# A change to a kernel

A Trainium2 kernel in raw Bass. Each change is traced through the code before it is run; then its result is given, and at the end why.

## The inputs

From the reference program:

~~~python
D_MODEL = 1024
BATCH = 1
SEQ = 256
DEPTH = 2
HEAD_DIM = 64
ATT_HEADS = D_MODEL // 128
ATT_WIDTH = ATT_HEADS * HEAD_DIM
DILATED_CONFIGS = ((128, 1), (512, 4), (2048, 16))
BLOCK = 128
ROPE_THETA = 10000.0
RWKV_HEAD = 64
RWKV_HEADS = D_MODEL // 128
RWKV_WIDTH = RWKV_HEADS * RWKV_HEAD
DECAY_LORA = 64
AAA_LORA = 64
GATE_LORA = 128
RWKV_COLS = 3 * RWKV_WIDTH + DECAY_LORA + AAA_LORA + GATE_LORA
GMLP_CHUNK = 128
GMLP_GROUPS = 8
GMLP_WIDTH = D_MODEL // 2
GMLP_GROUP_DIM = GMLP_WIDTH // GMLP_GROUPS
N_BRANCH = 3
IN_COLS = 3 * ATT_WIDTH + RWKV_COLS + 2 * GMLP_WIDTH + N_BRANCH * D_MODEL
D_FF = 2816
CONV_WIDTH = 3
RMS_EPS = 1e-6
LN_EPS = 1e-5
GN_EPS = 64e-5
NSA_HEADS = 8
NSA_GROUPS = 2
NSA_HPG = NSA_HEADS // NSA_GROUPS
NSA_DH = 64
CMP_BLOCK = 32
CMP_STRIDE = 16
CMP_HIDDEN = 256
SEL_BLOCK = 64
SEL_TOPN = 16
WINDOW = 512
Q_BLOCK = 64
GLA_HEADS = 4
GLA_DK = 128
GLA_DV = 256
GLA_RANK = 16
GLA_TAU = 16.0
GLA_CHUNK = 64
REL_BUCKETS = 32
EPS = 1e-6
def setup_inputs(seed=0):
    out = dict(first_inputs(seed))
    for name, value in second_inputs(seed + 1).items():
        if name != "x":
            out[name + "_2"] = value
    return out
def setup_inputs(seed=0):
    import zlib
    import numpy as np
    out = dict(_drawn_inputs(seed))
    spreads = {}
    factors = {'rwkv_w_up': 5.965,
     'rwkv_a0': 7.378,
     'rwkv_k_k': 4.948,
     'rwkv_k_a': 3.848,
     'rwkv_gn_w': 6.13,
     'rwkv_gn_b': 8.0,
     'gmlp_ln_g': 8.0,
     'gmlp_ln_b': 44.264,
     'gmlp_b_s': 4.614,
     'ffn_conv_b': 6.586,
     'cmp_pos_k_2': 4.334,
     'gla_a_b_2': 2.988}
    for name, (base, spread) in spreads.items():
        noise = np.random.default_rng([zlib.crc32(name.encode()), seed]).standard_normal(out[name].shape)
        drawn = base * np.exp(spread * noise) if base else spread * noise
        out[name] = __import__('jax').numpy.asarray(drawn.astype(out[name].dtype))
    for name, factor in factors.items():
        out[name] = (out[name] * factor).astype(out[name].dtype)
    return out
~~~

## The kernel

This version passes the check below. Parts that the changes do not touch are left out, as marked.

~~~python
from contextlib import ExitStack, contextmanager
import numpy as np
import concourse.bass as bass
from concourse import mybir
ALU = mybir.AluOpType
ACT = mybir.ActivationFunctionType
AX = mybir.AxisListType
F32 = mybir.dt.float32
F32R = mybir.dt.float32r
P = 128
TOK = 256
NT = TOK // P
D = 1024
KD = D // P
DEPTH = 2
HEADS = 8
DH = 64
WIDTH = HEADS * DH
NB = WIDTH // P
D_FF = 2816
NF = D_FF // P
# ... lines 22 to 28 left out
DECAY = float(np.exp(-0.5))
RMS_EPS, LN_EPS, GN_EPS = 1e-6, 1e-5, 64e-5
NEG = -1e30
SLOTS = 2
# ... lines 33 to 38 stand in the diff
NG = GH * GV // P
CONSTS = ["ident", "blockones", "ones", "strict_up", "incl_up", "strict_lo"] + [f"level{i}" for i in range(6)] + ["lower0", "upper"]
def shape_constants():
    i = np.arange(P)
# ... lines 43 to 62 left out
    tiles = rows.reshape(NT, P, -1).transpose(1, 0, 2)
# ... lines 64 to 67 left out
    onehot = (np.arange(32)[:, None] == bucket[None, ::-1]).astype(np.float32)
# ... lines 69 to 71 left out
        self.sem, self.base = sem, 0
    def at(self, n):
        return self.base + n
class Steps(Signal):
    def __init__(self, sem):
        super().__init__(sem)
        self.moving = 0
# ... lines 79 to 82 left out
    def settle(self, eng):
        eng.wait_ge(self.sem, self.moving + self.base)
# ... lines 85 to 90 left out
    steps.moving = it * per
    yield
    assert steps.base - start == per, (steps.base - start, per)
    steps.moving = 0
# ... lines 95 to 109 left out
class Program:
    def __init__(self, nc, ctx):
        self.nc, self.ctx, self.flags = nc, ctx, {}
        self.chunk = self.group = self.phase = self.chunks = 0
# ... lines 114 to 118 left out
    def sem(self, name):
        return self.ctx.enter_context(self.nc.semaphore(name))
    def sb(self, name, shape, dtype=F32):
        return self.ctx.enter_context(self.nc.sbuf_tensor(name, shape, dtype))
    def flag(self, name):
        if name not in self.flags:
            self.flags[name] = Signal(self.sem(name))
        return self.flags[name]
    def all_flags(self):
        return [self.pe_steps, self.act_steps, self.dve_steps, self.pool_steps] + self.slot_landed + list(self.flags.values())
    def end_layer(self):
# ... lines 130 to 134 left out
        self.chunk = self.group = self.phase = 0
# ... lines 136 to 143 left out
    def _(pe):
        meet(pe)
    @block.scalar
    def _(act):
        meet(act)
    @block.vector
    def _(dve):
        meet(dve)
    @block.gpsimd
    def _(pool):
        meet(pool)
def stream(block, k, weights, n):
    k.chunks = n
    @block.sync
    def _(sp):
        split = k.flag("split_low")
        def one(i, j):
            if not isinstance(i, int) or i >= SLOTS:
                sp.wait_ge(split.sem, i + (1 - SLOTS))
            source = weights[bass.ds(i, 1)].rearrange("a p n -> (a p) n")
            sp.dma_start(k.slots[j % SLOTS][:], source).then_inc(k.slot_landed[j % SLOTS].sem, 16)
        repeat(sp, n, SLOTS, one, peel=SLOTS)
def split_high(act, k, n, parity):
# ... lines 167 to 170 left out
    if not isinstance(n, int) or n >= SLOTS:
        act.wait_ge(k.flag("slot_used").sem, n + (1 - SLOTS))
    k.nc.scalar.activation(k.high[slot][:], k.slots[slot][:], ACT.Copy).then_inc(k.flag("split_high").sem, 1)
def split_low(eng, k, n, parity):
# ... lines 175 to 177 left out
    eng.wait_ge(k.flag("split_high").sem, n + 1)
    eng.tensor_tensor(k.low[slot][:], k.slots[slot][:], k.high[slot][:].bitcast(F32),
                      ALU.subtract).then_inc(k.flag("split_low").sem, 1)
def slot_wait(pe, k, n, parity, shape):
    pe.wait_ge(k.flag("split_low").sem, n + 1)
    view = lambda s: s[:, :].rearrange("p (k n) -> p k n", k=shape)
    return view(k.high[parity % SLOTS]), view(k.low[parity % SLOTS])
def split_product(k, out, lhsT, rhs, start, stop):
    (lh, ll), (rh, rl) = lhsT, rhs
    nc_matmul(k, out, lh, rh, start, False)
    nc_matmul(k, out, lh, rl, False, False)
    return nc_matmul(k, out, ll, rh, False, stop)
# ... lines 190 to 198 left out
def product(block, k, kind, width, groups, ktiles=KD, moving=None, stationary=None,
            act=None, dve=None, dve_per=0, unroll=2, low="vector"):
    per = ktiles // 4 if kind == "token" else 1
    first, group0 = k.chunk, k.group
    used = k.flag("slot_used")
# ... lines 204 to 207 left out
    def _(pe):
        def step(i, j):
            ps = k.pair[(group0 + j) % 2]
            bank_wait(pe, k, i, evac)
            for h in range(per):
                wh, wl = slot_wait(pe, k, i * per + (first + h), first + j * per + h, nk)
                if kind == "token":
                    for kt in range(4):
                        for t in range(NT):
                            last = kt == 3 and h == per - 1
                            ins = split_product(k, ps[:, t, 0:width], stationary(4 * h + kt, t, i),
                                                (wh[:, kt, :], wl[:, kt, :]), kt == 0 and h == 0, last)
                else:
# ... lines 221 to 227 stand in the diff
    def program(eng, fn, s, split, st, per_steps):
        def read_out(i, j):
            eng.wait_ge(used.sem, i * per + (first + per))
            fn(i, j, k.pair[(group0 + j) % 2]).then_inc(s.sem, 1)
# ... lines 232 to 242 left out
    def _(eng):
        program(eng, act, k.flag("act_evac"), split_high, None, 0)
    @block.vector
    def _(eng):
        if dve or low == "vector":
            program(eng, dve, k.flag("dve_evac"), split_low if low == "vector" else None, k.dve_steps, dve_per)
    @block.gpsimd
    def _(eng):
        if low == "gpsimd":
            program(eng, None, None, split_low, None, 0)
    k.chunk += per * groups
    k.group += groups
def nc_matmul(k, out, lhsT, rhs, start, stop):
    return k.nc.tensor.matmul(out, lhsT, rhs, start=start, stop=stop)
# ... lines 257 to 261 left out
def ffn(block, k, add, conv=None):
    first, group0, n = k.chunk, k.group, NF // 2
    assert n % 2 == 1
    used, hidden = k.flag("slot_used"), k.flag("hidden_ready")
    act_evac, dve_evac = k.flag("act_evac"), k.flag("dve_evac")
# ... lines 267 to 272 left out
    def _(pe):
# ... lines 274 to 276 left out
        def down(i, j, parity):
            pe.wait_ge(hidden.sem, i + hidden.at(1))
            n_ = i * 3 + (first + 4) if not (isinstance(i, int) and i == n - 1) else first + 3 * n - 1
            wh, wl = slot_wait(pe, k, n_, parity, 2)
            for kk in range(2):
                for t in range(NT):
                    tok = slice(kk * TOK + t * P, kk * TOK + (t + 1) * P)
                    hh, hl = k.hid_high[:, j % 2, tok], k.hid_low[:, j % 2, tok]
                    for half in range(2):
                        cols = slice(half * 512, (half + 1) * 512)
# ... lines 287 to 289 left out
            ins.then_inc(used.sem, 1)
        def step(i, j):
            ps = k.pair[(group0 + j) % 2]
            if not isinstance(i, int) or i >= 2:
                pe.wait_ge(hidden.sem, i + hidden.at(-1))
            for h in range(2):
                wh, wl = slot_wait(pe, k, a_at(i) + h, a_at(j) + h, 8)
                for b in range(2):
                    for kt in range(8):
                        cols = slice(b * P, (b + 1) * P)
                        ins = split_product(k, ps[:, h, b * TOK:(b + 1) * TOK], (wh[:, kt, cols], wl[:, kt, cols]),
                                            k.h_parts(kt), kt == 0, kt == 7)
                ins.then_inc(used.sem, 1)
# ... lines 303 to 307 left out
    def _(act):
        def step(i, j):
# ... lines 310 to 316 left out
            else:
                act.wait_ge(used.sem, a_at(i) + 1)
                if not isinstance(i, int) or i >= 2:
                    act.wait_ge(hidden.sem, i + hidden.at(-1))
                nc.scalar.activation(y, k.pair[(group0 + j) % 2][:, 0, :], ACT.Silu).then_inc(activated.sem, 1)
# ... lines 322 to 324 left out
    def _(dve):
        def step(i, j):
            ps = k.pair[(group0 + j) % 2]
# ... lines 328 to 360 left out
        for half in range(2):
# ... lines 362 to 367 left out
def turn(block, k, src, ntiles, dst=None):
# ... lines 369 to 374 left out
    bank = lambda n: k.bank[4 + n][:, :].rearrange("p (b t) -> p b t", b=4)
# ... lines 376 to 380 left out
                ins = nc.tensor.transpose(k.bank[4 + n][:, i * P:(i + 1) * P], src[:, t, c:c + P], k.c("ident"))
# ... lines 382 to 403 left out
def operand(block, k, src, half, free):
    high, low, used = k.flag("operand_high"), k.flag("operand_low"), k.flag("slot_used")
    part = lambda x: x[:, 4 * half:4 * half + 4, :]
    @block.scalar
    def _(act):
        act.wait_ge(used.sem, free)
        k.nc.scalar.copy(part(k.h_high), src).then_inc(high.sem, 1)
    @block.vector
    def _(dve):
        dve.wait_ge(high.sem, high.at(1))
        k.nc.vector.tensor_tensor(part(k.h_low), src, part(k.h_high).bitcast(F32), ALU.subtract).then_inc(low.sem, 1)
    @block.tensor
    def _(pe):
        pe.wait_ge(low.sem, low.at(1))
    high.base += 1
    low.base += 1
def rms_norm(block, k, gain, shift=None, eps=RMS_EPS):
# ... lines 421 to 448 left out
        self.tile, self.size, self.at = tile, size, 0
# ... lines 450 to 468 left out
    S = a.take(HEADS, NT, TOK)
# ... lines 470 to 476 left out
        src = qkv[:, t, 0:2 * WIDTH].rearrange("p (h x d) -> p x h d", h=16, x=2)
        dst = rot[:, t, :].rearrange("p (h x d) -> p x h d", h=16, x=2)
# ... lines 479 to 487 left out
    def _(dve):
        rotate(nc.vector.tensor_tensor, k.dve_steps, dve, 0)
    @block.gpsimd
    def _(pool):
        rotate(nc.gpsimd.tensor_tensor, k.pool_steps, pool, 1)
# ... lines 493 to 504 left out
    def out(act, b):
        act.wait_ge(mixed.sem, mixed.at(2 * b + 2))
        nc.scalar.copy(yT[:, b, :], k.bank[4 + b % 2][:, 0:TOK]).then_inc(yread.sem, 1)
# ... lines 508 to 582 left out
    a.at = mark
# ... lines 584 to 590 left out
                ins = nc.tensor.transpose(k.bank[4 + t][:, b * P:(b + 1) * P], src[:, b, t * P:(t + 1) * P], k.c("ident"))
            ins.then_inc(turned.sem, 1)
    @block.scalar
    def _(act):
        for t in range(NT):
            act.wait_ge(turned.sem, turned.at(t + 1))
            nc.scalar.copy(dst[:, t, :], k.bank[4 + t][:, :]).then_inc(read.sem, 1)
# ... lines 598 to 708 left out
            v.tensor_tensor(wide8(Z), wide8(Z), over("ident"), ALU.add)
            v.tensor_tensor(wide8(X), wide8(X), over("ident"), ALU.add).then_inc(masked.sem, 1)
# ... lines 711 to 769 left out
    AR, BT, KT, g, bonus, Btok, Ktok, Vtok, y, S, W, U, ends = keep
    T2, T3, T4, small = scratch
# ... lines 772 to 782 left out
    def _(pool):
        nc.gpsimd.tensor_tensor(diff[:, 0:7, 1:TOK], zT[:, 0:7, 0:TOK - 1], zT[:, 0:7, 1:TOK], ALU.subtract)
        nc.gpsimd.tensor_scalar(diff[:, 0:7, 0:1], zT[:, 0:7, 0:1], -1.0, None, ALU.mult)
    @block.vector
    def _(dve):
        v.tensor_tensor(diff[:, 7:NZ, 1:TOK], zT[:, 7:NZ, 0:TOK - 1], zT[:, 7:NZ, 1:TOK], ALU.subtract)
        v.tensor_scalar(diff[:, 7:NZ, 0:1], zT[:, 7:NZ, 0:1], -1.0, None, ALU.mult)
    phase_end(block, k)
    @block.vector
    def _(dve):
        for b in list(range(12, NZ)) + list(range(12)):
            v.scalar_tensor_tensor(zT[:, b, :], diff[:, b, :], k.col["mu"][:, b:b + 1], zT[:, b, :], ALU.mult, ALU.add)
    phase_end(block, k)
    @block.scalar
    def _(act):
        nc.scalar.activation(th[0:64, :], zT[0:64, 12, :], ACT.Tanh)
        nc.scalar.activation(sgx, zT[:, 13, :], ACT.Sigmoid)
# ... lines 800 to 811 left out
    def _(act):
        nc.scalar.activation(T0f, big[0], ACT.Sigmoid)
        for b in range(NB):
            nc.scalar.activation(T1[:, b, :], four(1)[:, b, :], ACT.Sigmoid, bias=blk("a0", b))
    @block.vector
    def _(dve):
        v.tensor_copy(g, big[2])
        for b in range(NB):
            steps.did(v.tensor_scalar(T5[:, b, :], K[:, b, :], blk("k_k", b), None, ALU.mult))
# ... lines 821 to 837 left out
    def _(pe):
        for half in range(2):
            nc_matmul(k, big[2][:, half * 512:(half + 1) * 512], k.c("blockones"),
                      diff[:, 2 * half:2 * half + 2, :].rearrange("p b t -> p (b t)"), True, True)
    @block.scalar
    def _(act):
        nc.scalar.activation(T2, four(0), ACT.Exp, scale=-DECAY)
        nc.scalar.activation(T3, four(0), ACT.Exp, scale=DECAY)
        nc.scalar.activation(T4, four(1), ACT.Exp, scale=-DECAY)
    @block.vector
    def _(dve):
        steps.did(v.tensor_tensor(T0, R, K, ALU.mult))
        steps.settle(dve)
        for b in range(NB):
            v.tensor_scalar(T0[:, b, :], T0[:, b, :], blk("r_k", b), None, ALU.mult)
    phase_end(block, k)
    @block.tensor
    def _(pe):
        for half in range(2):
            nc_matmul(k, big[3][:, half * 512:(half + 1) * 512], k.c("blockones"), T0f[:, half * 512:(half + 1) * 512],
                      True, True)
    @block.scalar
    def _(act):
        nc.scalar.activation(diff[:, 4:8, :], four(2), ACT.Sqrt)
    @block.gpsimd
    def _(pool):
        nc.gpsimd.tensor_copy(ends, T2[:, :, CHUNK - 1:TOK:CHUNK])
        nc.gpsimd.tensor_tensor(AR[:, :, 1, :], R, T2, ALU.mult)
        nc.gpsimd.tensor_tensor(KT, K, T3, ALU.mult)
# ... lines 867 to 881 left out
    for src, dst in ((BT, Btok), (KT, Ktok), (V, Vtok)):
        turn_back(block, k, src, dst)
    @block.vector
    def _(dve):
        v.memset(S[:, 0], 0.0)
# ... lines 887 to 891 left out
        def _(pe):
            for half in range(2):
                nc_matmul(k, big[0][:, half * 512:(half + 1) * 512], k.c("blockones"), x[:, half * 512:(half + 1) * 512],
                          True, True)
# ... lines 896 to 898 left out
    def _(dve):
        steps.did(v.scalar_tensor_tensor(y, big[0], -1.0 / DH, y, ALU.mult, ALU.add))
        steps.settle(dve)
        v.tensor_tensor(T0f, y, y, ALU.mult)
# ... lines 903 to 905 left out
    def _(dve):
        v.tensor_scalar(T0f, big[0], 1.0 / DH, GN_EPS, ALU.mult, ALU.add)
    phase_end(block, k)
    @block.scalar
    def _(act):
        nc.scalar.activation(T0f, T0f, ACT.Sqrt)
# ... lines 912 to 933 left out
    def _(pool):
        nc.gpsimd.tensor_tensor(w_s.rearrange("p (g i) -> p g i", g=HEADS), w_s.rearrange("p (g i) -> p g i", g=HEADS),
                                k.c("upper").unsqueeze(1).to_broadcast([P, HEADS, P]), ALU.mult)
# ... lines 937 to 947 left out
    def _(act):
        for t in range(NT):
            nc.scalar.activation(k.xn[:, t, 0:WIDTH], vv(t), ACT.Square, accum_out=k.stat[:, t:t + 1])
    phase_end(block, k)
    @block.vector
    def _(dve):
        v.tensor_scalar(k.stat[:, 2:4], k.stat[:, 0:2], 1.0 / WIDTH, LN_EPS, ALU.mult, ALU.add)
    phase_end(block, k)
    @block.scalar
    def _(act):
        nc.scalar.activation(k.stat[:, 4:6], k.stat[:, 2:4], ACT.Sqrt)
# ... lines 959 to 987 left out
    def tiles(m):
        return m.reshape(-1, P, m.shape[1]).transpose(1, 0, 2).reshape(P, SLOT)
    def token(m, kt=4):
# ... lines 991 to 998 left out
    token, channel, ffn = chunk_arrays()
# ... lines 1000 to 1009 left out
    cols = [col(v["c"][0]), col(v["rwkv_mu"][l]), col(v["rwkv_a0"][l]), col(v["rwkv_k_k"][l]), col(v["rwkv_k_a"][l]),
            col(v["rwkv_r_k"][l].reshape(-1)), col(v["rwkv_gn_w"][l]), col(v["rwkv_gn_b"][l]),
            col(v["ffn_conv_w"][l].reshape(-1)), col(v["ffn_conv_b"][l]), v["gmlp_b_s"][l].T]
# ... lines 1013 to 1015 left out
    spread = [v["norm_mix"][l], v["norm_ffn"][l], v["gmlp_ln_g"][l], v["gmlp_ln_b"][l]]
    return [np.concatenate(cols, 1), np.concatenate(wide, 1), np.concatenate(rows), np.concatenate(spread)]
def columns(tile, sizes):
    out, at = {}, 0
# ... lines 1020 to 1026 left out
    used, summed, copied, c_ready = k.flag("ada_used"), k.flag("ada_summed"), k.flag("ada_copied"), k.flag("c_ready")
    groups = 3
    both = lambda g: [k.big[2 * (g % 2) + half] for half in range(2)]
# ... lines 1030 to 1052 left out
        pe.wait_ge(k.flag("small_landed").sem, k.flag("small_landed").base)
# ... lines 1054 to 1076 left out
def first_layer(block, k, A, l):
    nc = k.nc
    a = k.arena
    a.at = 0
# ... lines 1081 to 1083 left out
    small = k.flag("small_landed")
    rowb = a.take(6 * D)
    cact, spread = a.take(KD), a.take(2 * D)
    parts = lambda kt, t: (k.h_high[:, kt, t * P:(t + 1) * P], k.h_low[:, kt, t * P:(t + 1) * P])
    tok = lambda kt, t, i: parts(kt, t)
    row = lambda name: A[name][bass.ds(l, 1)]
# ... lines 1090 to 1093 left out
        for dst, src in ((rowb[0:1, :], row("rows1")[:, 0:6 * D]), (k.w0[0:1, :], row("rows1")[:, 6 * D:6 * D + WIDTH]),
                         (spread, row("spread1")[:, 0:2 * D].partition_broadcast(P).rearrange("p a n -> p (a n)"))):
# ... lines 1096 to 1103 left out
    def _(act):
        split_high(act, k, 0, 0)
# ... lines 1106 to 1117 left out
    a.at = body
# ... lines 1119 to 1125 left out
    a.at = body
# ... lines 1127 to 1132 left out
    S, W, U, ends = a.take(2, NB, 64), a.take(WIDTH), a.take(WIDTH), a.take(NB, NCH)
# ... lines 1134 to 1139 left out
    def _(act):
        act.dma_start(lora, row("wide1")[:, :, 0:2 * WIDTH].rearrange("a p n -> (a p) n")).then_inc(small.sem, 16)
# ... lines 1142 to 1145 left out
    def _(pe):
        pe.wait_ge(small.sem, small.base)
    phase_end(block, k)
    rwkv(block, k, zT, lora, scratch, (AR, BT, KT, g, bonus, Btok, Ktok, Vtok, y, S, W, U, ends), yT[:, NB:2 * NB, :])
    a.at = body
# ... lines 1151 to 1153 left out
    def _(act):
        act.dma_start(k.ln, row("spread1")[:, 2 * D:2 * D + 2 * WIDTH].partition_broadcast(P).rearrange("p a n -> p (a n)")
                      ).then_inc(small.sem, 16)
        act.dma_start(w_s, row("wide1")[:, :, 2 * WIDTH:].rearrange("a p n -> (a p) n")).then_inc(small.sem, 16)
        act.wait_ge(small.sem, small.base + 32)
    small.base += 32
    both = token_out_dyn
# ... lines 1161 to 1164 left out
    a.at = body
    gates = a.take(NT, 3 * D)
# ... lines 1167 to 1183 left out
    def _(dve):
        merge(nc.vector.tensor_tensor, k.dve_steps, dve, 0)
    @block.gpsimd
    def _(pool):
        merge(nc.gpsimd.tensor_tensor, k.pool_steps, pool, 1)
# ... lines 1189 to 1196 left out
    a.at = body
# ... lines 1198 to 1201 left out
def gated_add(k, i, ps, gate):
    cols = slice(i * 512, (i + 1) * 512)
# ... lines 1204 to 1207 left out
        ins = k.nc.vector.tensor_tensor(k.x[:, t, cols], k.x[:, t, cols], k.xn[:, t, cols], ALU.add)
# ... lines 1209 to 1211 left out
def second_stream(v, l):
    token, channel, ffn = chunk_arrays()
    w = v["w_in_2"][l]
    out = ffn(v["ffn1_w_gate_2"][l], v["ffn1_w_up_2"][l], v["ffn1_w_down_2"][l])
    out += channel(w[:, :S_GA]) + token(v["cmp_k_w1_2"][l], 8) + token(v["cmp_v_w1_2"][l], 8)
    out += channel(w[:, S_QB:S_VB]) + token(w[:, S_VB:S_AL]) + token(w[:, S_RB:])
# ... lines 1218 to 1317 stand in the diff
    def _(dve):
        for n, name in enumerate(("pos_k", "pos_v")):
            for g in range(2):
                tokens = pairs[:, n, g, :].rearrange("p (c q) -> p q c", q=8)
# ... lines 1322 to 1327 left out
    parts = [x[:, :, :].rearrange("p a n -> p (a n)")[:, 0:size] for x in (k.hid_high, k.hid_low)]
    bh, bl = (x.rearrange("p (n q c) -> p n q c", n=2, q=16) for x in parts)
    @block.scalar
    def _(act):
        nc.scalar.copy(parts[0], whole)
    phase_end(block, k)
    @block.vector
    def _(dve):
        v.tensor_tensor(parts[1], whole, parts[0].bitcast(F32), ALU.subtract)
    phase_end(block, k)
    @block.tensor
    def _(pe):
        for n in range(2):
# ... lines 1341 to 1351 stand in the diff
        for c in range(first + 1, first + 5):
            split_high(act, k, c, c)
    @block.vector
    def _(dve):
        for c in range(first + 1, first + 5):
            split_low(dve, k, c, c)
    k.chunk += 4
    phase_end(block, k)
# ... lines 1360 to 1367 stand in the diff
        for hb in range(2):
            nc_matmul(k, k.bank[4][0:64, 0:2 * NC], k.col2["w2_k"][:, hb * DH:(hb + 1) * DH], hid[:, 0, hb, :], hb == 0, hb == 1)
        for g in range(2):
            for hb in range(2):
# ... lines 1372 to 1375 left out
    def _(dve):
        for half in range(2):
            v.tensor_copy(keysT[half * 64:half * 64 + 64, 0:2 * NC], k.bank[4][0:64, 0:2 * NC])
        v.tensor_copy(values[0:NC, :], k.bank[5][0:NC, 0:2 * DH])
    phase_end(block, k)
    a.at = mark
def nsa(block, k, qT, keysT, valuesT, kc, vc, gates, oT):
# ... lines 1383 to 1385 left out
    S = a.take(HEADS, NT, 2 * TOK)
# ... lines 1387 to 1395 left out
    def _(pe):
        for u, (h, t) in enumerate(units):
# ... lines 1398 to 1400 left out
            q = qT[p0:p0 + 64, h // 2, t * P:(t + 1) * P]
            for b in range(2):
                nc_matmul(k, k.bank[4 + u % 2][:, b * TOK:b * TOK + n], q, keysT[b][p0:p0 + 64, g, 0:n], True, True)
            nc_matmul(k, k.bank[6 + u % 2][:, 0:NC], q, kc[p0:p0 + 64, g * NC:(g + 1) * NC], True,
# ... lines 1405 to 1410 stand in the diff
                n = (t + 1) * P
                dve.wait_ge(scored.sem, scored.at(u + 1))
                v.tensor_tensor(SS(h, t), k.bank[4 + u % 2][:, :].rearrange("p (b s) -> p b s", b=2)[:, :, 0:n],
                                k.bias[:, h, t, 0:n].unsqueeze(1).to_broadcast([P, 2, n]), ALU.add).then_inc(took.sem, 1)
                v.tensor_tensor(C[:, h, t, 0:NC], k.bank[6 + u % 2][:, 0:NC], k.bias[:, h, t, 31:TOK:16],
                                ALU.add).then_inc(took.sem, 1)
            if u >= 1:
# ... lines 1418 to 1420 left out
                v.tensor_reduce(mx[:, t, h, 0:1], C[:, h, t, 0:NC], AX.X, ALU.max, negate=True).then_inc(maxed.sem, 1)
# ... lines 1422 to 1433 left out
    def _(dve):
        k.dve_steps.did(v.reciprocal(k.rec[:, 0:48], k.tot[:, 0:48]))
        k.dve_steps.settle(dve)
        v.tensor_tensor(k.rec[:, 0:48], k.rec[:, 0:48], gates, ALU.mult)
# ... lines 1438 to 1441 left out
    base = lambda h: 4 * (h % 2)
    def mix(pe, h):
# ... lines 1444 to 1453 left out
        nc_matmul(k, o, vc[0:NC, g], CT[0:NC, h % 2, :], False, True).then_inc(mixed.sem, 1)
# ... lines 1455 to 1467 left out
                ins = nc.tensor.transpose(k.bank[base(h) + 2][0:NC, t * P:(t + 1) * P], C[:, h, t, 0:NC], k.c("ident"))
# ... lines 1469 to 1472 left out
    def out(act, b):
        act.wait_ge(mixed.sem, mixed.at(2 * b + 2))
        nc.scalar.copy(oT[:, b, :], k.bank[3 + 4 * (b % 2)][:, 0:TOK]).then_inc(yread.sem, 1)
    @block.scalar
    def _(act):
# ... lines 1478 to 1482 left out
        for h in range(HEADS):
# ... lines 1484 to 1488 left out
            nc.scalar.copy(PT[:, h % 2, 0, :], k.bank[base(h)][:, 0:384]).then_inc(pread[0].sem, 1)
# ... lines 1490 to 1493 left out
    def _(dve):
# ... lines 1495 to 1501 left out
        for h in range(HEADS):
# ... lines 1503 to 1508 left out
            v.tensor_copy(CT[0:NC, h % 2, :], k.bank[base(h) + 2][0:NC, 0:TOK]).then_inc(pread[1].sem, 1)
# ... lines 1510 to 1512 left out
    a.at = mark
# ... lines 1514 to 1523 left out
    S, ends = a.take(2, GH, GV), a.take(GH, NCH)
# ... lines 1525 to 1539 left out
        nc.scalar.activation(ex, ex, ACT.Ln, bias=1.0)
    phase_end(block, k)
    @block.vector
    def _(dve):
        v.scalar_tensor_tensor(la, big[0], 0.0, ex, ALU.min, ALU.subtract)
# ... lines 1545 to 1553 left out
    def _(dve):
        v.tensor_copy(B, flat4(big[0]))
    phase_end(block, k)
    @block.vector
    def _(dve):
        last = chunks(B)[:, :, :, CHUNK - 1:CHUNK]
        for h in range(GH):
            v.tensor_tensor(chunks(ks)[:, h], last[:, h].to_broadcast([P, NCH, CHUNK]), chunks(B)[:, h], ALU.subtract)
    @block.scalar
    def _(act):
        nc.scalar.activation(qd, flat4(big[0]), ACT.Exp, scale=1.0 / 16)
        nc.scalar.activation(ki, flat4(big[0]), ACT.Exp, scale=-1.0 / 16)
        nc.scalar.activation(ends, B[:, :, CHUNK - 1:TOK:CHUNK], ACT.Exp, scale=1.0 / 16)
    phase_end(block, k)
    @block.scalar
    def _(act):
        nc.scalar.activation(ks, ks, ACT.Exp, scale=1.0 / 16)
    @block.vector
    def _(dve):
        v.tensor_tensor(qd, qd, qT, ALU.mult)
        v.tensor_tensor(ki, ki, kT, ALU.mult)
    phase_end(block, k)
    @block.vector
    def _(dve):
        v.tensor_tensor(ks, ks, kT, ALU.mult)
        v.memset(S[:, 0], 0.0)
    @block.tensor
    def _(pe):
        for n in range(NT * GH):
            h, t = n % GH, slice((n // GH) * P, (n // GH + 1) * P)
            nc_matmul(k, big[1][:, n * P:(n + 1) * P], ki[:, h, t], qd[:, h, t], True, True)
    phase_end(block, k)
    @block.vector
    def _(dve):
        v.tensor_tensor(AT, big[1].rearrange("p (n t) -> p n t", t=P),
                        k.c("incl_up").unsqueeze(1).to_broadcast([P, NT * GH, P]), ALU.mult)
# ... lines 1590 to 1604 left out
        def _(dve):
            for h in range(GH):
                v.scalar_tensor_tensor(nxt[:, h, :], now[:, h, :], ends[:, h, c:c + 1],
                                       big[1][:, h * GV:(h + 1) * GV], ALU.mult, ALU.add)
        @block.scalar
        def _(act):
            nc.scalar.copy(o[rows, t, :], big[0][rows, :])
# ... lines 1612 to 1621 left out
    def _(dve):
        v.tensor_scalar(k.tot[:, 0:8], ss, 1.0 / GV, RMS_EPS, ALU.mult, ALU.add)
    phase_end(block, k)
    @block.scalar
    def _(act):
        nc.scalar.activation(k.rec[:, 0:8], k.tot[:, 0:8], ACT.Sqrt)
# ... lines 1628 to 1643 left out
    a.at = mark
def second_layer(block, k, A, l):
    nc = k.nc
    a = k.arena
    a.at = HEADS * NT * TOK
    small = k.flag("small_landed")
    row = lambda name: A[name][bass.ds(l, 1)]
    tok = lambda kt, t, i: parts(kt, t)
    cols = a.take(sum(SECOND_COLS.values()))
    k.col2 = columns(cols, SECOND_COLS)
    out_norm, k.a_w2 = a.take(D), a.take(WIDTH)
    body = a.at
    gain_landed = k.flag("gain_landed")
    parts = lambda kt, t: (k.h_high[:, kt, t * P:(t + 1) * P], k.h_low[:, kt, t * P:(t + 1) * P])
    stream(block, k, A["stream2"][bass.ds(l, 1)].rearrange("a c p n -> (a c) p n"), 105)
# ... lines 1659 to 1680 stand in the diff
            def _(act):
                act.dma_start(k.spread[:], row("spread2")[:, (n + 1) * D:(n + 2) * D].partition_broadcast(P).rearrange(
                    "p a n -> p (a n)")).then_inc(gain_landed.sem, 16)
# ... lines 1684 to 1689 stand in the diff
        ffn(block, k, lambda dve, half, ps: scaled_add(k, half, ps, 0.5))
        phase_end(block, k)
    feed_forward(0)
    a.at = body
# ... lines 1694 to 1704 stand in the diff
                                                      scale=DH ** -0.5))
    def split_pairs(i, j, ps):
        for n in range(2):
            for g in range(2):
                for par in range(2):
                    ins = nc.scalar.copy(pairs[par * 64:par * 64 + 64, n, g, :],
# ... lines 1711 to 1735 stand in the diff
    qb, kb, vb, rb = a.take(GH, TOK), a.take(GH, TOK), a.take(NT, GH * GV), a.take(NT, GH * GV)
    for dst, scale in ((qb, P ** -0.5), (kb, 1.0)):
        product(block, k, "channel", 256, 2, moving=k.h_parts, unroll=4,
# ... lines 1739 to 1746 left out
    a.at = mixers
# ... lines 1748 to 1760 left out
    def _(dve):
        nc.vector.tensor_tensor(gm[:, 0, 0:D], gm[:, 0, 0:D], gm[:, 0, D:2 * D], ALU.add)
    @block.gpsimd
    def _(pool):
        nc.gpsimd.tensor_tensor(gm[:, 1, 0:D], gm[:, 1, 0:D], gm[:, 1, D:2 * D], ALU.add)
# ... lines 1766 to 1773 left out
    def out(i, j, ps):
        for t in range(NT):
            ins = op(dst[:, t, bass.ds(i * 512, 512)], ps[:, t, :])
        return ins
    return out
def scaled_add(k, i, ps, factor):
    cols = slice(i * 512, (i + 1) * 512)
    for t in range(NT):
        ins = k.nc.vector.scalar_tensor_tensor(k.x[:, t, cols], ps[:, t, :], factor, k.x[:, t, cols], ALU.mult, ALU.add)
    return ins
def build(nc, A, O, dump=None):
    with ExitStack() as ctx:
# ... lines 1786 to 1793 left out
        k.hid_high, k.hid_low = k.sb("hid_high", [P, 2, 512], F32R), k.sb("hid_low", [P, 2, 512], F32R)
        k.high = [k.sb(f"high{i}", [P, SLOT], F32R) for i in range(SLOTS)]
        k.low = [k.sb(f"low{i}", [P, SLOT], F32R) for i in range(SLOTS)]
        k.h_parts = lambda kt: (k.h_high[:, kt, :], k.h_low[:, kt, :])
# ... lines 1798 to 1801 left out
        k.w0, k.spread = k.sb("w0", [1, WIDTH]), k.sb("spread", [P, D])
        k.arena = Arena(k.sb("arena", [P, 25200]), 25200)
        k.xn = k.sb("xn", [P, NT, D])
        banks = [ctx.enter_context(nc.psum_tensor(f"pair{i}", [P, 2, 512], F32)) for i in range(4)]
        k.pair, k.acc = banks[0:2], banks[2:4]
        k.big = [b[:].rearrange("p a n -> p (a n)") for b in banks]
# ... lines 1808 to 1826 stand in the diff
                             ).then_inc(small.sem, 16)
            @block.vector
            def _(dve):
                dve.wait_ge(small.sem, 16)
# ... lines 1831 to 1842 stand in the diff
                second_layer(block, k, A, l)
            k.end_layer()
        stored = ctx.enter_context(nc.semaphore("stored"))
        with nc.Block() as block:
            final_norm(block, "final_norm_2")
            @block.sync
            def _(sp):
                sp.wait_ge(k.flag("phase_arrived").sem, 4 * k.phase)
                sp.dma_start(O["out"].rearrange("a (t p) n -> p (a t) n", p=P), k.xn[:]).then_inc(stored, 16)
                sp.wait_ge(stored, 16)
def host_arrays(v):
# ... lines 1854 to 1860 stand in the diff
    out["stream2"] = f(np.stack([second_stream(v, l) for l in range(DEPTH)]))
    for name, parts in zip(("cols2", "a_w2", "rows2", "spread2"), zip(*[second_small(v, l) for l in range(DEPTH)])):
        out[name] = f(np.stack(parts))
# ... lines 1864 to 1869 left out
def kernel(**inputs):
# ... lines 1871 to 1874 left out
    A = {n[3:]: nc.dram_tensor(n, a.shape, mybir.dt.from_np(a.dtype), kind="ExternalInput").ap() for n, a in arrays.items()}
# ... lines 1876 to 1878 left out
~~~

## The check

Each version is built for the chip and then run in the instruction-level simulator with its race detector on. The run must end, and the outputs must be finite and agree with the reference within bounds. A version can fail by a data race, a semaphore race, a deadlock, NaN or inf, wrong values, a read of memory that it has not written, or a refusal by the build. The simulator fills memory that was never written with NaN and refuses most reads of bytes that still belong to an earlier tile. The race detector takes semaphore waits and drains, with what follows from them, as order. Queue order serves between TensorE's matmuls and transposes, except in the row-tile case below; on another engine it does not order a compute instruction's write after an earlier compute instruction's read, whatever the distance. It also counts as data races, when nothing orders them, two engines on one PSUM bank and 32-partition quadrant, reads included; two matmuls from different row tiles of one tiling mode into one bank and quadrant; and two Pool instructions in which different Q7 cores both read or both write the same 16 partitions, the cores being counted from each operand's start partition. A wait on an engine's compute instruction covers its earlier compute instructions. Most reads of SBUF or PSUM bytes last written under another tensor's name are refused, padding included.

## Change 1, to the kernel above

~~~diff
--- before.py
+++ after.py
@@ -33,6 +33,7 @@
 ADA_SLOTS = 3
 SLOT = 2048
 NC = 15
+GATE_AT, SMALL = 32, 56
 S_KV, S_GA, S_QB = 512, 1280, 1304
 S_KB, S_VB, S_AL, S_RB, S_GM = 1816, 2328, 3352, 3368, 4392
 GH, GV = 4, 256
@@ -221,7 +222,8 @@
                     for b in range(width // P):
                         for kt in range(8):
                             cols = slice(b * P, (b + 1) * P)
-                            ins = split_product(k, ps[:, 0, b * TOK:(b + 1) * TOK], (wh[:, kt, cols], wl[:, kt, cols]),
+                            o = ps[:, b, 0:TOK] if act and dve else ps[:, 0, b * TOK:(b + 1) * TOK]
+                            ins = split_product(k, o, (wh[:, kt, cols], wl[:, kt, cols]),
                                                 moving(kt), kt == 0, kt == 7)
                 ins.then_inc(used.sem, 1)
         repeat(pe, groups, unroll, step, peel=peel)
@@ -1218,100 +1220,64 @@
     out += token(v["w_branch_nsa_2"][l]) + token(v["w_branch_gla_2"][l]) + token(v["w_out_2"][l])
     out += ffn(v["ffn2_w_gate_2"][l], v["ffn2_w_up_2"][l], v["ffn2_w_down_2"][l])
     return np.stack(out)
-SECOND_COLS = {"pos_k": 16, "pos_v": 16, "w_small": KD * 40, "w2_k": 2 * DH, "w2_v": 2 * DH}
+SECOND_COLS = {"pos_k": 16, "pos_v": 16, "w_small": KD * SMALL, "w2_k": 2 * DH, "w2_v": 2 * DH}
 def second_small(v, l):
     pos = lambda p: p.reshape(16, 2, DH).transpose(1, 2, 0).reshape(P, 16)
     tiles = lambda m: m.reshape(-1, P, m.shape[1]).transpose(1, 0, 2).reshape(P, -1)
     w = v["w_in_2"][l]
     cols = [pos(v["cmp_pos_k_2"][l]), pos(v["cmp_pos_v_2"][l]),
-            tiles(np.concatenate([w[:, S_GA:S_QB], w[:, S_AL:S_RB]], 1)), tiles(v["cmp_k_w2_2"][l]),
+            tiles(np.concatenate([w[:, S_AL:S_RB], np.zeros((D, GATE_AT - 16), np.float32), w[:, S_GA:S_QB]], 1)), tiles(v["cmp_k_w2_2"][l]),
             tiles(v["cmp_v_w2_2"][l])]
     rows = [v["gla_a_b_2"][l]]
     spread = [v["ffn1_norm_2"][l], v["mix_norm_2"][l], v["ffn2_norm_2"][l], v["gla_out_norm_2"][l]]
     return [np.concatenate(cols, 1), v["gla_a_w2_2"][l], np.concatenate(rows), np.concatenate(spread)]
-def distance_bias(block, k, A, nc):
+def distance_lines(block, k, A, nc):
     a = k.arena
     a.at = 0
-    k.bias = a.take(HEADS, NT, TOK)
     table, onehot, cols, line = a.take(HEADS), a.take(TOK), a.take(HEADS, P), a.take(HEADS, 512)
-    loaded, v = k.flag("small_landed"), nc.vector
-    pitch = HEADS * 512
+    loaded, v = k.flag("table_landed"), nc.vector
+    @block.vector
+    def _(dve):
+        dve.wait_ge(loaded.sem, 32)
+        for h in range(HEADS):
+            v.tensor_scalar(cols[0:32, h, :], k.c("ones")[0:32, :], table[0:32, h:h + 1], None, ALU.mult)
+        v.memset(line[:, :, TOK:512], NEG)
+    phase_end(block, k)
+    @block.tensor
+    def _(pe):
+        for h in range(HEADS):
+            nc_matmul(k, k.bank[h][:, 0:TOK], cols[0:32, h, :], onehot[0:32, :], True, True)
+    phase_end(block, k)
+    @block.vector
+    def _(dve):
+        for h in range(HEADS):
+            v.tensor_copy(line[:, h, 0:TOK], k.bank[h][:, 0:TOK])
+    phase_end(block, k)
     @block.sync
     def _(sp):
         sp.dma_start(table[0:32, :], A["rel_table"]).then_inc(loaded.sem, 16)
         sp.dma_start(onehot[0:32, :], A["c_onehot"]).then_inc(loaded.sem, 16)
-    @block.vector
-    def _(dve):
-        dve.wait_ge(loaded.sem, loaded.at(32))
-        for h in range(HEADS):
-            v.tensor_scalar(cols[0:32, h, :], k.c("ones")[0:32, :], table[0:32, h:h + 1], None, ALU.mult)
-        v.memset(line[:, :, TOK:512], NEG)
-    phase_end(block, k)
-    @block.tensor
-    def _(pe):
-        for h in range(HEADS):
-            nc_matmul(k, k.bank[h][:, 0:TOK], cols[0:32, h, :], onehot[0:32, :], True, True)
-    phase_end(block, k)
-    @block.vector
-    def _(dve):
-        for h in range(HEADS):
-            v.tensor_copy(line[:, h, 0:TOK], k.bank[h][:, 0:TOK])
-    phase_end(block, k)
-    @block.sync
-    def _(sp):
-        flat = k.lines.rearrange("(p n) -> p n", n=pitch)
+        flat = k.lines.rearrange("(p n) -> p n", n=HEADS * 512)
         sp.wait_ge(k.flag("phase_arrived").sem, 4 * k.phase)
         sp.dma_start(flat[0:P, :].rearrange("p (h n) -> p h n", h=HEADS), line).then_inc(loaded.sem, 16)
-        sp.wait_ge(loaded.sem, loaded.at(48))
+        sp.wait_ge(loaded.sem, 48)
+def distance_bias(block, k):
+    k.arena.at = 0
+    k.bias = k.arena.take(HEADS, NT, TOK)
+    pitch = HEADS * 512
+    @block.scalar
+    def _(act):
         for t in range(NT):
             c = TOK - 1 - t * P
             skewed = k.lines[c:c + P * (pitch - 1)].rearrange("(p n) -> p n", n=pitch - 1)
             for h in range(HEADS):
-                sp.dma_start(k.bias[:, h, t, :], skewed[:, h * 512:h * 512 + TOK]).then_inc(loaded.sem, 16)
-        sp.wait_ge(loaded.sem, loaded.at(48 + 16 * NT * HEADS))
-    loaded.base += 48 + 16 * NT * HEADS
-def keys_values(block, k, keys, values):
-    first, group0 = k.chunk, k.group
-    nc = k.nc
-    used, act_evac, dve_evac = k.flag("slot_used"), k.flag("act_evac"), k.flag("dve_evac")
-    ps = k.pair[group0 % 2]
-    @block.tensor
-    def _(pe):
-        for s in (act_evac, dve_evac):
-            if s.base > 0:
-                pe.wait_ge(s.sem, s.base)
-        wh, wl = slot_wait(pe, k, first, first, 8)
-        for kt in range(8):
-            split_product(k, ps[:, 0, 0:TOK], (wh[:, kt, 0:P], wl[:, kt, 0:P]), k.h_parts(kt), kt == 0, kt == 7)
-        for t in range(NT):
-            for kt in range(8):
-                x = tuple(h[:, t * P:(t + 1) * P] for h in k.h_parts(kt))
-                ins = split_product(k, ps[:, 1, t * P:(t + 1) * P], x, (wh[:, kt, P:2 * P], wl[:, kt, P:2 * P]),
-                                    kt == 0, kt == 7)
-        ins.then_inc(used.sem, 1)
-    @block.scalar
-    def _(act):
-        split_high(act, k, first + 1, first + 1)
-        act.wait_ge(used.sem, first + 1)
-        for g in range(2):
-            for half in range(2):
-                ins = nc.scalar.copy(keys[half * 64:half * 64 + 64, g, :], ps[g * 64:g * 64 + 64, 0, 0:TOK])
-        ins.then_inc(act_evac.sem, 1)
-    @block.vector
-    def _(dve):
-        split_low(dve, k, first + 1, first + 1)
-        dve.wait_ge(used.sem, first + 1)
-        nc.vector.tensor_copy(values, ps[:, 1, 0:TOK].rearrange("p (t n) -> p t n", t=NT)).then_inc(dve_evac.sem, 1)
-    act_evac.base += 1
-    dve_evac.base += 1
-    k.chunk += 1
-    k.group += 1
+                act.dma_start(k.bias[:, h, t, :], skewed[:, h * 512:h * 512 + TOK]).then_inc(k.bias_landed, 16)
 def compress(block, k, pairs, keysT, values):
     nc, v = k.nc, k.nc.vector
     a = k.arena
     mark = a.at
     blocks = a.take(2, 16, 2, NC)
-    hid = a.take(2, 2, 2 * NC)
+    hid, hid_tok = a.take(2, 2, 2 * NC), a.take(2, 2 * P)
     first = k.chunk
     used = k.flag("slot_used")
     @block.vector
@@ -1341,11 +1307,10 @@
             for h in range(2):
                 c = first + 2 * n + h
                 wh, wl = slot_wait(pe, k, c, c, 8)
-                for hb in range(2):
-                    for kt in range(8):
-                        cols, q = slice(hb * P, (hb + 1) * P), 8 * h + kt
-                        ins = split_product(k, k.bank[4 + 2 * n + hb][:, 0:2 * NC], (wh[:, kt, cols], wl[:, kt, cols]),
-                                            (bh[:, n, q, :], bl[:, n, q, :]), q == 0, q == 15)
+                for kt in range(8):
+                    q = 8 * h + kt
+                    ins = split_product(k, k.bank[4 + n][0:2 * NC, 0:2 * P], (bh[:, n, q, :], bl[:, n, q, :]),
+                                        (wh[:, kt, :], wl[:, kt, :]), q == 0, q == 15)
                 ins.then_inc(used.sem, 1)
     @block.scalar
     def _(act):
@@ -1360,8 +1325,19 @@
     @block.scalar
     def _(act):
         for n in range(2):
+            nc.scalar.activation(hid_tok[0:2 * NC, n, :], k.bank[4 + n][0:2 * NC, 0:2 * P], ACT.Silu)
+    phase_end(block, k)
+    @block.tensor
+    def _(pe):
+        for n in range(2):
             for hb in range(2):
-                nc.scalar.activation(hid[:, n, hb, :], k.bank[4 + 2 * n + hb][:, 0:2 * NC], ACT.Silu)
+                at = (2 * n + hb) * 2 * NC
+                nc.tensor.transpose(k.bank[7][:, at:at + 2 * NC], hid_tok[0:2 * NC, n, hb * P:(hb + 1) * P],
+                                    k.c("ident")[0:2 * NC, 0:2 * NC])
+    phase_end(block, k)
+    @block.vector
+    def _(dve):
+        v.tensor_copy(hid.rearrange("p n b c -> p (n b c)"), k.bank[7][:, 0:8 * NC])
     phase_end(block, k)
     @block.tensor
     def _(pe):
@@ -1405,6 +1381,7 @@
                       True).then_inc(scored.sem, 1)
     @block.vector
     def _(dve):
+        dve.wait_ge(k.bias_landed, 16 * NT * HEADS)
         for u in range(len(units) + 1):
             if u < len(units):
                 h, t = units[u]
@@ -1659,22 +1636,16 @@
     @block.scalar
     def _(act):
         spread = row("spread2").partition_broadcast(P).rearrange("p a n -> p (a n)")
-        for dst, src in ((k.spread[:], spread[:, 0:D]), (cols, row("cols2").rearrange("a p n -> (a p) n")),
+        act.dma_start(k.spread[:], spread[:, 0:D]).then_inc(gain_landed.sem, 16)
+        for dst, src in ((cols, row("cols2").rearrange("a p n -> (a p) n")),
                          (k.a_w2[0:16, :], row("a_w2").rearrange("a p n -> (a p) n")), (k.w0[0:1, :], row("rows2")),
                          (out_norm, spread[:, 3 * D:4 * D])):
             act.dma_start(dst, src).then_inc(small.sem, 16)
-        split_high(act, k, 0, 0)
-        act.wait_ge(small.sem, 80)
-    @block.vector
-    def _(dve):
-        split_low(dve, k, 0, 0)
-    small.base += 80
-    phase_end(block, k)
+    small.base += 64
     def norm(n):
         @block.vector
         def _(dve):
-            if n:
-                dve.wait_ge(gain_landed.sem, 16 * n)
+            dve.wait_ge(gain_landed.sem, 16 * (n + 1))
         rms_norm(block, k, k.spread[:])
         if n < 2:
             @block.scalar
@@ -1684,6 +1655,13 @@
     def feed_forward(n):
         a.at = body
         norm(n)
+        if n == 0:
+            @block.scalar
+            def _(act):
+                split_high(act, k, 0, 0)
+            @block.vector
+            def _(dve):
+                split_low(dve, k, 0, 0)
         turn(block, k, k.xn, KD)
         phase_end(block, k)
         k.ffn_act = a.take(2, 512)
@@ -1694,11 +1672,22 @@
     oT, obT = a.take(NB, TOK), a.take(NG, TOK)
     alT = a.take(TOK)
     mixers = a.at
+    small_high, small_low = (x[:, :, :].rearrange("p a n -> p (a n)")[:, 0:KD * SMALL].rearrange("p (k n) -> p k n", k=KD)
+                             for x in (k.hid_high, k.hid_low))
+    w_small = k.col2["w_small"].rearrange("p (k n) -> p k n", k=KD)
+    @block.scalar
+    def _(act):
+        act.wait_ge(small.sem, small.at(0))
+        nc.scalar.copy(small_high, w_small)
     norm(1)
+    @block.vector
+    def _(dve):
+        nc.vector.tensor_tensor(small_low, w_small, small_high.bitcast(F32), ALU.subtract)
     turn(block, k, k.xn, KD)
     phase_end(block, k)
     qT, pairs, keys, values = a.take(NB, TOK), a.take(2, 2, P), a.take(2, 2, TOK), a.take(2, NT, P)
     gates, kc, vc = a.take(NT * 24), a.take(32), a.take(2 * DH)
+    valuesT, gatesT = a.take(2, TOK), a.take(TOK)
     flat = lambda x: x.rearrange("p b t -> p (b t)")
     product(block, k, "channel", 256, 2, moving=k.h_parts, unroll=4,
             act=lambda i, j, ps: nc.scalar.activation(flat(qT[:, 2 * i:2 * i + 2, :]), ps[:, 0, :], ACT.Copy,
@@ -1711,25 +1700,45 @@
                                          ps[g * 64:g * 64 + 64, 0, n * TOK + par:(n + 1) * TOK:2])
         return ins
     product(block, k, "channel", 256, 1, moving=k.h_parts, act=split_pairs)
+    def both_halves(dst):
+        def out(i, j, ps):
+            for g in range(2):
+                for half in range(2):
+                    ins = nc.scalar.copy(dst[half * 64:half * 64 + 64, g, :], ps[g * 64:g * 64 + 64, 0, 0:TOK])
+            return ins
+        return out
     for n in range(2):
-        keys_values(block, k, keys[:, n], values[:, n])
-    wsm = k.col2["w_small"].rearrange("p (k n) -> p k n", k=KD)
-    @block.tensor
-    def _(pe):
-        for t in range(NT):
-            for kt in range(KD):
-                for n, x in enumerate(parts(kt, t)):
-                    nc_matmul(k, k.bank[4][:, t * 24:(t + 1) * 24], x.bitcast(F32), wsm[:, kt, 0:24], kt + n == 0,
-                              kt == KD - 1 and n == 1)
+        product(block, k, "channel", 256, 1, moving=k.h_parts, act=both_halves(keys[:, n]),
+                dve=lambda i, j, ps, n=n: nc.vector.tensor_copy(valuesT[:, n, :], ps[:, 1, 0:TOK]))
+    @block.tensor
+    def _(pe):
         for kt in range(KD):
-            for n, x in enumerate(k.h_parts(kt)):
-                nc_matmul(k, k.bank[5][0:16, 0:TOK], wsm[:, kt, 24:40], x.bitcast(F32), kt + n == 0,
-                          kt == KD - 1 and n == 1)
-    phase_end(block, k)
-    @block.scalar
-    def _(act):
-        nc.scalar.activation(gates, k.bank[4][:, 0:48], ACT.Sigmoid)
-        nc.scalar.copy(alT[0:16, :], k.bank[5][0:16, 0:TOK])
+            ins = split_product(k, k.bank[4][0:SMALL, 0:TOK], (small_high[:, kt, :], small_low[:, kt, :]), k.h_parts(kt),
+                                kt == 0, kt == KD - 1)
+    phase_end(block, k)
+    @block.tensor
+    def _(pe):
+        for n in range(2):
+            for t in range(NT):
+                nc.tensor.transpose(k.bank[5][:, (2 * n + t) * P:(2 * n + t + 1) * P], valuesT[:, n, t * P:(t + 1) * P],
+                                    k.c("ident"))
+    @block.scalar
+    def _(act):
+        nc.scalar.activation(gatesT[GATE_AT:SMALL, :], k.bank[4][GATE_AT:SMALL, 0:TOK], ACT.Sigmoid)
+        nc.scalar.copy(alT[0:16, :], k.bank[4][0:16, 0:TOK])
+    phase_end(block, k)
+    @block.tensor
+    def _(pe):
+        for t in range(NT):
+            nc_matmul(k, k.bank[6][:, t * 24:(t + 1) * 24], gatesT[GATE_AT:SMALL, t * P:(t + 1) * P],
+                      k.c("ident")[GATE_AT:SMALL, GATE_AT:SMALL], True, True)
+    @block.scalar
+    def _(act):
+        nc.scalar.copy(values.rearrange("p n t d -> p (n t d)"), k.bank[5])
+    phase_end(block, k)
+    @block.scalar
+    def _(act):
+        nc.scalar.copy(gates, k.bank[6][:, 0:48])
     compress(block, k, pairs, kc, vc)
     nsa(block, k, qT, [keys[:, 0], keys[:, 1]], [values[:, 0], values[:, 1]], kc, vc, gates, oT)
     a.at = mixers
@@ -1808,19 +1817,24 @@
         k.bank = [banks[i // 2][:, i % 2, :] for i in range(8)]
         k.lines = nc.dram_tensor("bias_lines", [(P + 1) * HEADS * 512], F32, kind="Internal").ap()
         loaded = ctx.enter_context(nc.semaphore("consts_loaded"))
+        k.bias_landed = ctx.enter_context(nc.semaphore("bias_landed"))
         with nc.Block() as block:
             @block.sync
             def _(sp):
                 sp.dma_start(square[:], A["c_square"]).then_inc(loaded, 16)
                 sp.dma_start(rows[:], A["c_rows"]).then_inc(loaded, 16)
                 sp.dma_start(k.x[:], A["x"].rearrange("a (t p) n -> p (a t) n", p=P)).then_inc(loaded, 16)
-                sp.wait_ge(loaded, 48)
+            @block.vector
+            def _(dve):
+                dve.wait_ge(loaded, 48)
+            distance_lines(block, k, A, nc)
+        k.end_layer()
         with nc.Fori(0, DEPTH) as l:
             with nc.Block() as block:
                 first_layer(block, k, A, l)
             k.end_layer()
-        small = k.flag("final_norm_landed")
         def final_norm(block, name):
+            small = k.flag("final_norm_landed")
             @block.sync
             def _(sp):
                 sp.dma_start(k.spread[:, 0:D], A[name].partition_broadcast(P).rearrange("p a n -> p (a n)")
@@ -1831,12 +1845,12 @@
             small.base += 16
             rms_norm(block, k, k.spread[:, 0:D])
         with nc.Block() as block:
+            distance_bias(block, k)
             final_norm(block, "norm_final")
             @block.vector
             def _(dve):
                 nc.vector.tensor_copy(k.x[:], k.xn[:])
             phase_end(block, k)
-            distance_bias(block, k, A, nc)
         k.end_layer()
         with nc.Fori(0, DEPTH) as l:
             with nc.Block() as block:
@@ -1854,7 +1868,8 @@
     f = lambda a: np.ascontiguousarray(a)
     out = dict(shape_constants())
     out["x"] = v["x"]
-    out["ada"] = f(v["w_ada"].reshape(DEPTH, KD, P, 3, SLOT).transpose(0, 3, 1, 2, 4)).reshape(DEPTH, 3 * KD, P, SLOT)
+    ada = [v["w_ada"][l].reshape(KD, P, 3, SLOT).transpose(2, 0, 1, 3).reshape(3 * KD, P, SLOT) for l in range(DEPTH)]
+    out["ada"] = f(np.stack(ada))
     out["stream1"] = f(np.stack([first_stream(v, l) for l in range(DEPTH)]))
     for name, parts in zip(("cols1", "wide1", "rows1", "spread1"), zip(*[first_small(v, l) for l in range(DEPTH)])):
         out[name] = f(np.stack(parts))
~~~

### Trace

1. Hunks in order.
   - Constants `GATE_AT, SMALL = 32, 56`.
   - `product`: a channel product with both `act` and `dve` writes `ps[:, b, 0:TOK]`, one bank per block.
   - `SECOND_COLS`/`second_small`: small weights become 16 alpha, 16 zero and 24 gate columns.
   - `distance_bias` is split: `distance_lines` (flag `table_landed`, arena, banks 0-7, `k.lines`) and `distance_bias` (16 ACT DMAs, `bias_landed`). `keys_values` is removed.
   - `compress`: hidden values are made token-major in banks 4 and 5, then transposed through bank 7.
   - `nsa`: DVE waits for `bias_landed`.
   - `second_layer` start: spread moves to `gain_landed`, `small` gets four DMAs, a phase end goes, and the chunk 0 split moves.
   - Small weights are split into `hid_high`/`hid_low`. Keys and values use `product`. `valuesT` and `gatesT` are transposed in banks 5 and 6.
   - `build`: lines are made in the first block, `end_layer` is added, and the `final_norm_landed` lookup moves. Host `ada` is rebuilt.

2. First block. `k.c("ones")` is read by DVE after `dve.wait_ge(loaded, 48)`, three DMAs of 16, and `dve.wait_ge(loaded.sem, 32)`, two DMAs of 16. Sync no longer waits for the constants itself. PE reads `cols` and `onehot` one phase later, which carries both waits. The line store waits for `4 * k.phase` = 12 arrivals after three phases, so it cannot supply counts 33 to 48 early. `sp.wait_ge(loaded.sem, 48)` then covers 16+16+16. Arena use is 8+256+1024+4096 = 5384 words, and the first layer takes it only after the block and `end_layer`.

3. Skewed reads. The largest index with t=0 is 127*4095 + 255 + 3584 + 255 = 524159, below the 128*4096 = 524288 words stored. The slice end, 255 + 128*4095 = 524415, is inside 129*4096 = 528384. ACT issues the reads in a later block than sync's completed wait.

4. Can the bias be read early, or overwritten while in flight? ACT issues NT*HEADS = 16 DMAs of 16, total 256. `dve.wait_ge(k.bias_landed, 16 * NT * HEADS)` asks for 256, the full count. The Trainium skill's DMA page says intermediate counts prove nothing when DMAs share a semaphore; here only the full sum is used. The semaphore is not in `all_flags`, so the second trip still sees 256. Bias occupies arena words 0-4095 and `second_layer` starts at `HEADS * NT * TOK` = 4096. Both printed bias reads are in that DVE function. This closes.

5. Start of `second_layer`. `gain_landed` gets 16 before norm 0, then 16 more after each of norms 0 and 1; waits are 16, 32 and 48. The next spread DMA is issued after `rms_norm`, in the position it had before. `small` receives 4*16 = 64, and base becomes 64 before `act.wait_ge(small.sem, small.at(0))`, so ACT waits for all four. Are columns, `a_w2`, `w0` or `out_norm` wanted earlier? The first printed use is the `w_small` copy after that wait. DVE reads `w_small` after norm 1, whose phases separate it from ACT.

6. Chunk 0 split. ACT reaches `split_high(act, k, 0, 0)` after norm 0, and DVE's `split_low` waits on `split_high` reaching 1. Sync loads chunks 0 and 1 without a split wait. The first user is the FFN's PE, after `turn` and a phase end. No engine waits on the split inside norm 0, so no cycle appears.

7. `hid_high`/`hid_low` reuse. 8*56 = 448 words fit in 1024. The last FFN reads end at `feed_forward`'s phase end, before the ACT copy. `small_low` is written before `turn`, and its phase end precedes PE's read. `compress` rewrites the buffers with 960 words after at least four later phase ends. Nothing overlaps.

8. Key/value products. For n=0, b=0 writes keys to `ps[:, 0, 0:256]` and b=1 writes values to `ps[:, 1, 0:256]`. ACT reads only the first and DVE only the second, so there are separate banks. Weight columns 0-127 and 128-255 are the halves the old routine used. Each product consumes one chunk and one group, as before. The evacuation counts: ACT and DVE each add one through `read_out`. PE's reuse of a pair depends on `bank_wait` and `evac`, whose lines are left out. Could another channel product with both callbacks expect the old layout? The printed ones pass `act` only; two engines reading one bank would have been a conflict risk there, but the hidden calls cannot be checked.

9. Small product. Stationary is 56 columns, moving 256, output `bank[4][0:56]`, start at kt 0, stop at kt 7, with three split terms. Bank 4 is outside the pairs (banks 0-3). Alpha lands in partitions 0-15 and gates in 32-55, both legal quadrant starts. ACT writes `gatesT[32:56]` and `alT[0:16]` from them. Meanwhile PE writes bank 5 only.

10. Transposes. `valuesT` fills bank 5 at (2n+t)*128, last end 512, and matches `values` in (n, t, d) order. Next phase: `gatesT[32:56, ...]` against `ident[32:56, 32:56]`, K=24, gives [128, 24] in bank 6 at 0 and 24. Both matmuls share the row tile at 32, so the row-tile conflict is absent. The Trainium skill's TensorE page allows starts at 0/32/64/96. The second start clears bits in bank 6 but not data, and the first group is already complete. ACT reads bank 5 at that time, then bank 6 after a phase end. The gate layout is again t*24 plus column, and sigmoid before transposition gives the same values.

11. `compress`. For n=0 and 1, q runs 0 to 15 into bank 4+n, shape [30, 256], one group per bank. SiLU fills partitions 0-29 of `hid_tok`. The transposes take [30, 128] with a 30 by 30 identity to [128, 30] at 0, 30, 60 and 90 of bank 7. The copy takes 8*15 = 120 words, equal to 2*2*30, in n, hb, column order as the later matmuls expect. Each handoff has a phase end. Bank 6's gate read is ACT's earlier work and bank 6 is untouched until `nsa`. The chunk schedule still begins with `first` and splits `first + 1` to `first + 4`.

12. Space. Columns are 16+16+448+256 = 736 words, formerly 608, so body is 4096+736+1024+512 = 6368. Mixers begin at 6368+1024+2048+256 = 9696. Through `gatesT` the total is 13744, and S adds 8192, giving 21936 of 25200. The rest of `nsa` must fit in 3264 words; its declarations are left out. The printed CT (512) and a two-by-two 384-word PT (1536) would fit. GLA grows by only 128 words, but its full total cannot be formed.

13. Final norm and host data. The flag is fetched per call, and each call ends in a layer reset or the program's end, with 16 landed. Host `ada[l]` has order (3, KD, P, SLOT), the same as the old transpose. The bias DMAs may still be running at the block boundary, but their semaphore is not among those in `all_flags`.

14. Weighing. No printed line gives a fault. The riskiest new access is the DVE bias read of asynchronously loaded arena words, closed by the wait for 256. The remaining doubt is hidden arena sizes and `bank_wait`. The forecast is a pass.

Verdict before the run: it passes the check (chance of passing: 83 in 100).

### Result

The version passed the check.

## Why change 1 passed

A near version failed with a data race:

~~~text
PsumBankConflict: PSUM bank conflict (core 0): Activation READ(pair1) and the earlier DVE READ(pair1) both use PSUM bank 2, partitions 0-31, and nothing orders them: the earlier instruction is DVE instruction #1145 and engine Activation is only synchronized with DVE instructions through #1143.
Prior Instruction I-7075 : DVE TensorCopy wait:S[slot_used]>=37 out=[dt.float32@arena_set+12976:[[25200, 128], [1, 256]]] in=[dt.float32@pair1_set+256:[[1024, 128], [1, 256]]]  update:S[dve_evac]++1
Current Instruction I-7066 : ACT TensorCopy wait:S[slot_used]>=37 out=[dt.float32@arena_set+11232:[[25200, 64], [1, 256]]] in=[dt.float32@pair1_set:[[1024, 64], [1, 256]]] 
~~~

From that version to this one:

~~~diff
--- before.py
+++ after.py
@@ -223,5 +223,6 @@
                         for kt in range(8):
                             cols = slice(b * P, (b + 1) * P)
-                            ins = split_product(k, ps[:, 0, b * TOK:(b + 1) * TOK], (wh[:, kt, cols], wl[:, kt, cols]),
+                            o = ps[:, b, 0:TOK] if act and dve else ps[:, 0, b * TOK:(b + 1) * TOK]
+                            ins = split_product(k, o, (wh[:, kt, cols], wl[:, kt, cols]),
                                                 moving(kt), kt == 0, kt == 7)
                 ins.then_inc(used.sem, 1)
@@ -1709,5 +1710,5 @@
     for n in range(2):
         product(block, k, "channel", 256, 1, moving=k.h_parts, act=both_halves(keys[:, n]),
-                dve=lambda i, j, ps, n=n: nc.vector.tensor_copy(valuesT[:, n, :], ps[:, 0, TOK:2 * TOK]))
+                dve=lambda i, j, ps, n=n: nc.vector.tensor_copy(valuesT[:, n, :], ps[:, 1, 0:TOK]))
     @block.tensor
     def _(pe):
~~~

The easiest place to break was the key/value evacuation. In `product`, ACT and DVE both wait for the same `slot_used` count and then read the same pair, with nothing between them. What keeps it right is `o = ps[:, b, 0:TOK] if act and dve else ps[:, 0, b * TOK:(b + 1) * TOK]`, matched by the DVE reader `ps[:, 1, 0:TOK]`. Keys then sit in the pair's first bank and values in its second.

The near version left both blocks in one bank, with DVE reading `ps[:, 0, TOK:2 * TOK]`. Its message names that pair: a DVE read of `pair1_set+256` (I-7075) and an ACT read of `pair1_set` (I-7066), both waiting for `slot_used` >= 37, in bank 2, partitions 0-31. Disjoint columns do not help.

The deciding rule is that two engines may not use one bank and quadrant unordered, reads included. The message and the check state it. The Trainium skill's PSUM page agrees and reports ACT-read against DVE-read raising `PSUM_COLLISION` on trn2. The near version on a chip: not run. The old `keys_values` was protected by its own layout, with keys in `ps[:, 0, 0:TOK]` and values in `ps[:, 1, 0:TOK]`.

The trace in hindsight. The forecast was right. Step 8 decided it: it set keys and values in separate banks, kept ACT to the first and DVE to the second, and named two engines reading one bank as the risk. Recounted: the largest skewed index 524159, 736 column words, mixers at 9696, 13744 after `gatesT`, 21936 with S. The message's offsets 11232 and 12976 agree with that layout for `keys` and `valuesT`. Step 14 ranked the bias read as riskiest, although the near version failed at step 8's place. Step 8's reuse of a pair rested on the left-out `bank_wait` and `evac` lines, and step 12 on left-out `nsa` sizes; the pass settles both doubts for this build in the simulator.

To carry over. When a special routine is folded into a shared helper whose output two engines evacuate on the same wait, check that the producer's layout and both readers' slices give each engine its own PSUM bank, since disjoint columns in one bank still conflict.
